# A change to a kernel

A Trainium2 kernel in raw Bass. Each change is traced through the code before it is run; then its result is given, and at the end why.

## The inputs

From the reference program:

~~~python
D_MODEL = 1024
BATCH = 1
SEQ = 1024
DEPTH = 1
EXPAND = 2
D_INNER = EXPAND * D_MODEL
D_CONV = D_INNER // 2
D_RET = D_INNER - D_CONV
RET_HEADS = 4
RET_QK_DIM = 256
RET_V_DIM = D_RET // RET_HEADS
CONV_WIDTH = 31
CHUNK = 128
ROPE_BASE = 10000.0
NORM_EPS = 1e-6
N_IN = 3 * D_CONV + 2 * RET_HEADS * RET_QK_DIM + 2 * D_RET
_first_inputs = first_inputs
_narrow_inputs = first_inputs
CHUNK_2 = 64
D_MIX = D_MODEL
HEAD_DIM = 64
GROUP_W = D_MIX // 4
A_GROUPS = GROUP_W // HEAD_DIM
A_BLOCK = 128
B_HEADS = GROUP_W // HEAD_DIM
B_PREV_CHUNKS = 8
B_BAND = (B_PREV_CHUNKS + 1) * CHUNK_2
REL_CLIP = 128
C_HEADS = GROUP_W // HEAD_DIM
IDX_HEADS = 8
IDX_DIM = 64
TOPK_MAX = 256
Q_BLOCK = 128
T5_BUCKETS = 32
T5_MAX_DIST = 128
N_MEM = 256
M_HEADS = GROUP_W // HEAD_DIM
DEEPNORM_ALPHA = (2 * DEPTH) ** 0.25
DEEPNORM_BETA = (8 * DEPTH) ** -0.25
LN_EPS = 1e-5
D_IN = sum(SPLITS)
_first_inputs_2 = second_inputs
_narrow_inputs_2 = second_inputs
CHUNK_3 = 64
D_FF = 2816
def setup_inputs(seed=0):
    out = dict(first_inputs(seed))
    for name, value in second_inputs(seed + 1).items():
        if name != "x":
            out[name + "_2"] = value
    for name, value in third_inputs(seed + 2).items():
        if name != "x":
            out[name + "_3"] = value
    return out
def setup_inputs(seed=0):
    import zlib
    import numpy as np
    out = dict(_drawn_inputs(seed))
    spreads = {}
    factors = {}
    for name, (base, spread) in spreads.items():
        noise = np.random.default_rng([zlib.crc32(name.encode()), seed]).standard_normal(out[name].shape)
        drawn = base * np.exp(spread * noise) if base else spread * noise
        out[name] = __import__('jax').numpy.asarray(drawn.astype(out[name].dtype))
    for name, factor in factors.items():
        out[name] = (out[name] * factor).astype(out[name].dtype)
    return out
~~~

## The kernel

This version passes the check below. Parts that the changes do not touch are left out, as marked.

~~~python
from contextlib import ExitStack
import numpy as np
import concourse.bass as bass
from concourse import mybir
F32 = mybir.dt.float32
F32R = mybir.dt.float32r
I32 = mybir.dt.int32
ACT = mybir.ActivationFunctionType
ALU = mybir.AluOpType
AXX = mybir.AxisListType.X
P = 128
S = 1024
D = 1024
KT = D // P
TT = S // P
HALF = 512
# ... lines 17 to 25 left out
D_FF = 2816
FT = D_FF // P
# ... lines 28 to 42 left out
class Count:
    def __init__(self, eng, sem):
        self.eng, self.sem, self.n = eng, sem, 0
    def then(self, ins):
        self.n += 1
        ins.then_inc(self.sem, 1)
        self.eng.wait_ge(self.sem, self.n)
    def mark(self, ins):
        self.n += 1
        ins.then_inc(self.sem, 1)
    def settle(self):
        self.eng.wait_ge(self.sem, self.n)
def bcast(ap, offset, n, reps=P):
    return bass.AP(ap.tensor, offset, [[0, reps], [1, n]])
def build(nc, a, out):
    top = ExitStack()
    held = []
    def sem(name):
        held.append(nc.alloc_semaphore(name))
        return held[-1]
# ... lines 63 to 66 left out
    def at(kb, name, shape, dt=F32):
        size = 4 * int(np.prod(shape[1:]))
        assert kb * 1024 + size <= 206 * 1024, (name, kb, size)
        return nc.alloc_sbuf_tensor_at(name, shape, dt, offset=17 * 1024 + int(kb * 1024))
    with top:
# ... lines 72 to 76 left out
        eps5 = at(4.125, "eps5", [P, 1])
        ones_col = at(4.1875, "ones_col", [P, 1])
        wt = at(5, "wt", [P, 2, KT, P])
        pair = [top.enter_context(nc.psum_tensor(f"pair{i}", [P, 2, HALF], F32)) for i in range(4)]
# ... lines 81 to 83 left out
        def flat(pr):
            return pr[:, :, :].rearrange("p a b -> p (a b)")
# ... lines 86 to 115 left out
        with nc.Block() as block:
            @block.sync
            def _(sp):
                sp.dma_start(cols[:], a["cols"]).then_inc(consts_in, 16)
                sp.dma_start(ident[:], a["ident"]).then_inc(consts_in, 16)
                sp.dma_start(adab[:], bcast(a["ada_b"], 0, 3 * D)).then_inc(consts_in, 16)
                for k in range(KT):
                    if k >= 3:
                        sp.wait_ge(ada_used, k - 2)
                    sp.dma_start(ada[:, k % 3, :], a["ada_w"][k * P:(k + 1) * P, :]).then_inc(ada_in[k % 3], 16)
                first_tiles(sp, a["w_conv"], 0, glu_w)
            @block.scalar
            def _(act):
                act.dma_start(x_sb[:], a["x"].rearrange("(t p) d -> p t d", p=P)).then_inc(x_in, 16)
                act.wait_ge(consts_in, 48)
                nc.scalar.activation(cact[:], col("c"), ACT.Silu).then_inc(cact_done, 1)
                act.wait_ge(x_in, 16)
                for t in range(TT):
                    if t:
                        act.wait_ge(ss_done, t)
                    nc.scalar.activation(junk[:], x_sb[:, t, :], ACT.Square,
                                         accum_out=ss[:, t:t + 1]).then_inc(ss_done, 1)
                act.wait_ge(ss_done, TT)
                act.wait_ge(eps_set, 1)
                nc.scalar.activation(rstd[:], ss[:], ACT.Sqrt, bias=eps6[:], scale=1.0 / D).then_inc(std_done, 1)
                act.wait_ge(diag_done, 1)
                for k in range(KT):
                    act.wait_ge(xt_done, k + 1)
                    if k >= 2:
                        act.wait_ge(u_lo_ok, k - 1)
                    nc.scalar.activation(u_raw[:, k % 2, :], flat(pair[(3 + k) % 4]), ACT.Identity,
                                         bias=msum[:, k:k + 1], scale=g1[:, k:k + 1]).then_inc(xt_free, 1)
            @block.vector
            def _(dve):
                chain = Count(dve, dve1)
# ... lines 151 to 184 left out
            def _(pe):
                for k in range(KT):
                    pe.wait_ge(cb_done, KT)
                    pe.wait_ge(ada_in[k % 3], 16 * (k // 3 + 1))
                    for n in range(6):
                        last = nc.tensor.matmul(pair[n // 2][:, n % 2, :], cb[:, k, :],
                                                ada[:, k % 3, n * HALF:(n + 1) * HALF],
                                                start=(k == 0), stop=(k == KT - 1))
                    if k < KT - 1:
                        last.then_inc(ada_used, 1)
                last.then_inc(mod_done, 1)
                pe.wait_ge(xn_done, TT)
                pe.wait_ge(consts_in, 48)
                for k in range(KT):
                    if k == 1:
                        pe.wait_ge(diag_done, 1)
                    if k >= 4:
                        pe.wait_ge(xt_free, k - 3)
                    for t in range(TT):
                        last = nc.tensor.transpose(pair[(3 + k) % 4][:, t // 4, (t % 4) * P:(t % 4 + 1) * P],
                                                   x_sb[:, t, k * P:(k + 1) * P], ident[:])
                    last.then_inc(xt_done, 1)
# ... lines 207 to 224 left out
        def split_tiles(pool, parts, n, ready, hi_ok, split, used, base):
            w_hi, w_lo = parts
# ... lines 227 to 236 left out
        def products(bank, w, x, k, n_k, first=True, last=True):
# ... lines 238 to 422 left out
        def first_vector(dve):
# ... lines 424 to 458 left out
            def deviation():
                dve.wait_ge(std_ok, 1)
                nc.vector.reciprocal(inv[:], inv[:]).then_inc(inv_ok, 1)
# ... lines 462 to 703 left out
        def ret_vector(dve):
            chain = Count(dve, ret_dve)
# ... lines 706 to 769 left out
        def project_out(tag, lhs, w_tile, w_order, w_loads, res_src, xt, tmp, small, g_bc, b_bc, g_src, b_src, dst,
# ... lines 771 to 802 left out
            def run_tensor(pe, tail=()):
# ... lines 804 to 811 left out
                def product(n, k, t, h):
                    bank = pair[t % 2][:, h, :]
# ... lines 814 to 881 left out
            def run_vector(dve):
                chain = Count(dve, own)
# ... lines 884 to 976 left out
        def out_sync(sp):
# ... lines 978 to 981 left out
            def residual(t):
                sp.dma_start(xo[t % 3][:], a["x"][t * P:(t + 1) * P, :]).then_inc(res_in[t % 3], 16)
            def store(t):
                sp.wait_ge(h_ok, t + 1)
                sp.dma_start(h2[t * P:(t + 1) * P, :], xo[t % 3][:]).then_inc(h2_out[t % 3], 16)
# ... lines 987 to 1114 left out
        def out_vector(dve):
            def add(j, t):
# ... lines 1117 to 1301 left out
        def mix_tensor(pe):
            def row_projection(step, n):
                c0, c1 = row_columns(n)
                pe.wait_ge(row_lo, step + 1)
                for t in range(TT):
# ... lines 1307 to 1309 left out
                    bank = row_bank(j)[:, 0:c1 - c0]
# ... lines 1311 to 1442 left out
        def mix_vector(dve):
            chain = Count(dve, a_own)
            ROWS_AT = [2, 4, 5, 6, 7, 9, 10, 11]
            def row_low(step, n):
                dve.wait_ge(row_hi, step + 1)
                nc.vector.tensor_tensor(w_row[n][2][:], w_row[n][1][:], w_row[n][0][:].bitcast(F32),
                                        ALU.subtract).then_inc(row_lo, 1)
            def row_evacuation(step, t):
# ... lines 1451 to 1453 left out
                nc.vector.tensor_tensor(row2[:, t, c0:c1], row_bank(j)[:, 0:c1 - c0], b_row[:, c0:c1],
                                        ALU.add).then_inc(row_ok, 1)
# ... lines 1456 to 1469 left out
            def gate_norm():
# ... lines 1471 to 1473 left out
                for t in range(TT):
                    nc.vector.scalar_tensor_tensor(row2[:, t, 0:MEM], row2[:, t, 0:MEM], rva[:, t:t + 1], a_b_bc[:],
                                                   ALU.mult, ALU.add).then_inc(a_v_ok, 1)
            def gate_product(c):
# ... lines 1478 to 1480 left out
                nc.vector.tensor_tensor(u, flat(pair[c]), u, ALU.mult).then_inc(a_mul, 1)
# ... lines 1482 to 1502 left out
            for n, (t, g) in enumerate(logits):
# ... lines 1504 to 1509 left out
                else:
                    dve.wait_ge(acc_ok, n)
                    nc.vector.scalar_tensor_tensor(sc, relu[:, n % 2, 0:w], iws[:, t, g:g + 1], sc, ALU.mult,
                                                   ALU.add).then_inc(acc_ok, 1)
# ... lines 1514 to 1525 left out
            nc.vector.tensor_scalar(thr, found, TOPK - 0.5, 1.0, ALU.is_ge, ALU.subtract).then_inc(thr_ok, 1)
# ... lines 1527 to 1553 left out
            nc.vector.tensor_scalar(room, found, -1.0, float(TOPK), ALU.mult, ALU.add).then_inc(tie_step, 1)
            for n in range(TIES_AHEAD):
                tie_operation(dve, n)
        def tie_operation(dve, n):
# ... lines 1558 to 1563 left out
            elif i == 1:
                nc.vector.tensor_tensor_scan(out=x, data0=ones_col[:].broadcast_to([P, (t + 1) * P]), data1=x, initial=0.0,
                                             op0=ALU.mult, op1=ALU.add).then_inc(tie_step, 1)
# ... lines 1567 to 1572 left out
            else:
                nc.vector.tensor_scalar(sc, sc, 1.0, -NEG, ALU.subtract, ALU.mult).then_inc(tie_step, 1)
# ... lines 1575 to 1604 left out
        for n in range(N_ITEMS):
            tiles = width(n) // P
# ... lines 1607 to 1643 left out
        def attend_tensor(pe):
            def scores(n):
                g, t, p = at_items[n]
                first, _ = g["span"](t)
# ... lines 1648 to 1663 left out
            def transposes(n):
                for u in units_of[n]:
                    _, hh, k0, count = units[u]
# ... lines 1667 to 1674 left out
            def values(n):
                g, t, p = at_items[n]
                first, tiles = g["span"](t)
# ... lines 1678 to 1698 left out
        def attend_scalar(act):
            def exponent(n, hh):
# ... lines 1701 to 1705 left out
                nc.scalar.activation(s_, s_ if g["bias"] else score_view(n, hh), ACT.Exp,
                                     bias=nmax[:, n % 2 * 2 + hh:n % 2 * 2 + hh + 1],
                                     accum_out=sums[:, n % 4 * 2 + hh:n % 4 * 2 + hh + 1]).then_inc(ex_ok, 1)
            def copies(n, hh):
                for u in units_of[n]:
                    _, h_, k0, count = units[u]
# ... lines 1712 to 1716 left out
                    nc.scalar.activation(at_items[n][0]["pt"][:, n % 2 * 2 + hh, k0 * P:(k0 + count) * P],
                                         t_bank[u % 2][:, 0:count * P], ACT.Copy).then_inc(pt_ok, 1)
# ... lines 1719 to 1724 left out
        def attend_vector(dve):
            def maxima(n, hh):
# ... lines 1727 to 1734 left out
                else:
                    if n >= 2:
                        dve.wait_ge(attr_mm, last_unit[n - 2])
                    bias, mask = g["bias"](2 * p + hh, t, w), g["mask"](t)
                    if mask is None:
                        nc.vector.tensor_tensor_reduce(out=s_, in0=p_, in1=bias, scale=1.0, scalar=LOWEST,
                                                       op0=ALU.add, op1=ALU.max, accum_out=m_).then_inc(maxed, 1)
                        dve.wait_ge(maxed, biased[n] + hh + 1)
                        dve.sem_inc(drained, 1)
                    else:
                        nc.vector.tensor_tensor(s_, p_, bias, ALU.add).then_inc(drained, 1)
                        dve.wait_ge(drained, biased[n] + hh + 1)
                        dve.wait_ge(tie_step, 1 + 6 * (t - 1))
                        nc.vector.tensor_tensor_reduce(out=s_, in0=s_, in1=mask, scale=1.0, scalar=LOWEST,
                                                       op0=ALU.add, op1=ALU.max, accum_out=m_).then_inc(maxed, 1)
                    dve.wait_ge(maxed, biased[n] + hh + 1)
                    nc.vector.tensor_scalar(nmax[:, i:i + 1], m_, -1.0, None, ALU.mult).then_inc(sc_max, 1)
            def reciprocals(n):
# ... lines 1753 to 1756 left out
                nc.vector.reciprocal(rsum[:, at0:at0 + 2], sums[:, at0:at0 + 2]).then_inc(inv_sums, 1)
                dve.wait_ge(inv_sums, n + 1)
                nc.vector.tensor_copy(sums_rep[:, n % 2, :, :], rsum[:, at0:at0 + 2].rearrange(
                    "p (h o) -> p h o", o=1).broadcast_to([P, 2, 64])).then_inc(rs_ok, 1)
            def mix(n):
                g, t, p = at_items[n]
                tok = slice(t * P, (t + 1) * P)
# ... lines 1764 to 1790 left out
        with nc.Block() as block:
            @block.sync
            def _(sp):
                first_sync(sp)
                ret_sync(sp)
                out_sync(sp)
                mix_sync(sp)
                attend_sync(sp)
            @block.tensor
            def _(pe):
                first_tensor(pe)
                ret_tensor(pe)
                out_tensor(pe)
                mix_tensor(pe)
                attend_tensor(pe)
            @block.scalar
            def _(act):
                first_scalar(act)
                ret_scalar(act)
                out_scalar(act)
                mix_scalar(act)
                attend_scalar(act)
            @block.vector
            def _(dve):
                first_vector(dve)
                ret_vector(dve)
                out_vector(dve)
                mix_vector(dve)
                attend_vector(dve)
            @block.gpsimd
            def _(pool):
                ret_gpsimd(pool)
                mix_gpsimd(pool)
# ... lines 1824 to 1830 left out
        def first_of_third(sp):
            for n in range(2):
                sp.dma_start(wt[:, n, :, :], w3_tile(n).rearrange("p (k c) -> p k c", k=KT)).then_inc(p3_w[n], 16)
        h3 = nc.dram_tensor("h3", (S, D), F32, kind="Internal").ap()
        ALPHA = float(2.0 ** 0.25)
        second_out = project_out("out2", lambda k, t: mixedT[:, k, t * P:(t + 1) * P], lambda k: w_o2[:, k, :],
# ... lines 1837 to 1840 left out
                    bias=(at(169, "bo2", [P, D]), a["b_out2"]),
# ... lines 1842 to 1886 left out
        def items_in(w):
            first = PER_TILE * (w - FIRST_WINDOW) + LOOK
# ... lines 1889 to 1913 left out
        with nc.Block() as block:
            @block.sync
            def _(sp):
                second_out[0](sp)
                sp.wait_ge(second_mm, TT)
                for n in range(2, N_J3):
                    if n >= 3:
                        sp.wait_ge(tile3_mm, n - 2)
                    src = w3_tile(n).rearrange("p (k c) -> p k c", k=KT) if n < N_T3 else a["w_i3"][:, n - N_T3, :]
                    sp.dma_start(p3_raw[n % 3] if n < N_T3 else raw_slot(n), src).then_inc(p3_w[n % 3], 16)
                sp.wait_ge(i_mm, TT)
                for k in (0, 2):
                    sp.dma_start(w_o3[:, k:k + 2, :], a["w_out3"][:, k:k + 2, :]).then_inc(wo3_early, 16)
            @block.gpsimd
            def _(pool):
                def low(n):
                    pool.wait_ge(w3_hi, n + 1)
                    nc.gpsimd.tensor_tensor(half_slot3(p3_lo[n % 3], n), raw_slot(n),
                                            half_slot3(p3_hi(n), n).bitcast(F32), ALU.subtract).then_inc(w3_lo, 1)
# ... lines 1933 to 1955 left out
            def _(pe):
                def level(n):
# ... lines 1958 to 1960 left out
                    bank = pair[2 + n % 2]
# ... lines 1962 to 1973 left out
                    for c in range(TT):
                        tok = slice(c * P, (c + 1) * P)
# ... lines 1976 to 2041 left out
                for c in range(TT):
                    tok = slice(c * P, (c + 1) * P)
# ... lines 2044 to 2065 left out
            def _(act):
                def high(n):
# ... lines 2068 to 2072 left out
                    nc.scalar.activation(half_slot3(p3_hi(n), n), raw_slot(n), ACT.Copy).then_inc(w3_hi, 1)
# ... lines 2074 to 2088 left out
                def rows(n):
# ... lines 2090 to 2092 left out
                    nc.scalar.activation(decay(n), flat(pair[2 + n % 2]), ACT.Copy).then_inc(rows_ok, 1)
# ... lines 2094 to 2099 left out
                for w in range(N_T3):
# ... lines 2101 to 2113 left out
                    nc.scalar.activation(p3[:, P3_ORDER[w], :], flat(p3_pair(w)),
                                         (ACT.Copy, ACT.Silu, ACT.Sigmoid, ACT.Silu)[P3_ORDER[w] // 4]).then_inc(p3_out, 1)
# ... lines 2116 to 2118 left out
                for i, t in enumerate(I_ORDER):
                    if t % 2 == 0:
                        act.wait_ge(i_mm, i + 1)
                        nc.scalar.activation(vi[:, t, :], pair[t // 2][:, t % 2, :], ACT.Copy).then_inc(i_out, 1)
                for c in range(TT):
# ... lines 2124 to 2131 left out
                    nc.scalar.activation(sd3, ms3, ACT.Sqrt, bias=eps6[:], scale=1.0 / P).then_inc(sd3_ok, 1)
# ... lines 2133 to 2137 left out
            def _(dve):
# ... lines 2139 to 2169 left out
                def forget(h):
                    f = p3[:, FT3 + h, :]
                    dve.wait_ge(p3_out, 6 + 2 * h)
                    nc.vector.tensor_scalar(f, f, lbs[:, 6, h:h + 1], lbs[:, 5, h:h + 1], ALU.mult,
                                            ALU.add).then_inc(forget_ok, 1)
# ... lines 2175 to 2177 left out
                    nc.vector.tensor_scalar(kT3[:, h % 2, :], f, -1.0, 1.0, ALU.mult, ALU.add).then_inc(forget_ok, 1)
                def cumulate(h):
                    f = p3[:, FT3 + h, :]
                    dve.wait_ge(ln_ok, h + 1)
                    for c in range(TT):
                        last = nc.vector.tensor_tensor_scan(out=f[:, c * P:(c + 1) * P],
                                                            data0=ones_col[:].broadcast_to([P, P]),
                                                            data1=f[:, c * P:(c + 1) * P], initial=0.0,
                                                            op0=ALU.mult, op1=ALU.add)
                    last.then_inc(cum_ok, 1)
                    dve.wait_ge(cum_ok, h + 1)
                def difference(n):
# ... lines 2190 to 2198 left out
                    nc.vector.tensor_tensor(e, b, b[:, :, m - 1:m].broadcast_to([P, S // size, size]),
                                            ALU.subtract).then_inc(diff_ok, 1)
# ... lines 2201 to 2212 left out
                def merge(n):
# ... lines 2214 to 2219 left out
                    if kind == "diag":
                        nc.vector.copy_predicated(score[:, h, :].rearrange("p (c s) -> p c s", s=P),
                                                  masks[:, 0:1, :].broadcast_to([P, TT, P]),
                                                  flat(pair[2 + n % 2]).rearrange("p (c s) -> p c s", s=P))\
# ... lines 2224 to 2228 left out
                    nc.vector.copy_predicated(to, m_.broadcast_to([P, TT, 64 // m, m]),
# ... lines 2230 to 2246 left out
                for i, t in enumerate(I_ORDER):
# ... lines 2248 to 2250 left out
                chain = Count(dve, own3)
                chain.then(nc.vector.memset(state3[:], 0.0))
                dve.wait_ge(el_ok, HEADS)
                def gate(c):
                    dve.wait_ge(ot3_mm, c + 1)
                    tok = slice(c * P, (c + 1) * P)
                    nc.vector.scalar_tensor_tensor(y3T[:, 4:8, tok],
                                                   pair[2][:, 0, :].rearrange("p (h s) -> p h s", s=P),
                                                   col("hgrn_gnorm"), p3[:, GT:GT + HEADS, tok], ALU.mult,
                                                   ALU.mult).then_inc(y3_ok, 1)
                for c in range(TT):
                    if c < TT - 1:
                        dve.wait_ge(st3_mm, c + 1)
                        dve.wait_ge(o3_mm, c + 1)
                        for h in range(HEADS):
                            nc.vector.scalar_tensor_tensor(state3[:, h, :], state3[:, h, :], elast[:, h, c:c + 1],
                                                           pair[1][:, 0, h * P:(h + 1) * P], ALU.mult,
                                                           ALU.add).then_inc(st3_ok, 1)
                    dve.wait_ge(sd3_ok, c + 1)
                    chain.then(nc.vector.reciprocal(rs3, sd3))
# ... lines 2271 to 2280 left out
        h4 = nc.dram_tensor("h4", (S, D), F32, kind="Internal").ap()
        up_w = [sem(f"up_w{s}") for s in range(2)]
        third_out = project_out("out3", lambda k, t: y3T[:, k, t * P:(t + 1) * P], lambda k: w_o3[:, k, :],
                    list(range(KT)), [(w_o3[:, k:k + 2, :], a["w_out3"][:, k:k + 2, :], k) for k in (4, 6)], h3,
                    at(148, "xt3", [P, 2, D]), None, at(160, "small6", [P, 32]), at(161, "lg3", [P, D]),
                    at(165, "lb3", [P, D]), a["ln1_g"], a["ln1_b"], h4, hT=h4T, alpha=ALPHA,
                    prefetch=lambda sp: first_tiles(sp, a["w_up"], 0, up_w), early=(wo3_early, 32),
                    split={"raw": y3T, "x": (h4T[0], at(84, "y3_lo", [P, KT, S], F32R)),
                           "w": (at(169, "w_o3_hi", [P, KT, D], F32R), at(116, "w_o3_lo", [P, KT, D], F32R))})
        gT = at(80, "gT", [P, FT, S])
        ua = at(168, "ua", [P, 4, S])
        up_parts = (at(184, "up_hi", [P, 2, KT, P], F32R), at(192, "up_lo", [P, 2, KT, P], F32R))
        up_first = [[at(kb, f"up_{name}{i}", [P, KT, P], F32R)[:] for kb, name in pl]
                    for i, pl in enumerate((((156, "hi"), (80, "lo")), ((201, "hi"), (9, "lo"))))]
        up_pairs = (3, 0, 1, 2)
        third_mm, third_stored = third_out[4:]
# ... lines 2297 to 2302 stand in the diff
                third_out[0](sp)
                for n in (2, 3):
                    sp.wait_ge(*((up_split, 3) if n == 2 else (up_mm, 4)))
                    sp.dma_start(wt[:, n % 2, :, :], a["w_up"][n, :, :].rearrange("p (k c) -> p k c", k=KT))\
                        .then_inc(up_w[n % 2], 16)
                load_tiles(sp, a["w_up"], 4, 2 * FT - 4, up_w, up_split, 4)
                sp.wait_ge(up_split, 2 + 2 * FT)
# ... lines 2310 to 2315 stand in the diff
                for n in range(4):
                    w_hi, w_lo = up_first[n] if n < 2 else [x[:, n % 2, :, :] for x in up_parts]
                    pool.wait_ge(up_w[n % 2], 16 * (n // 2 + 1))
                    if n >= 2:
                        pool.wait_ge(third_mm, TT)
                    nc.gpsimd.tensor_tensor(w_hi, wt[:, n % 2, :, :], ones_col[:].rearrange(
                        "p (a b) -> p a b", b=1).broadcast_to([P, KT, P]), ALU.mult).then_inc(up_hi, 1)
# ... lines 2323 to 2328 stand in the diff
                def up_half(n, h):
                    w = up_first[n] if n < 2 else [x[:, n % 2, :, :] for x in up_parts]
                    for k in range(KT):
                        last = products(pair[up_pairs[n]][:, h, :], [x[:, k, :] for x in w],
                                        [x[:, k, h * HALF:(h + 1) * HALF] for x in h4T], k, KT)
                    if h:
                        last.then_inc(up_mm, 1)
                def first_tokens(pe):
                    for n in range(2):
                        pe.wait_ge(up_split, n + 3)
                        up_half(n, 0)
                def last_tokens(pe):
                    for n in range(2):
                        up_half(n, 1)
                third_out[1](pe, tail=(first_tokens, last_tokens))
                for n in (2, 3):
                    pe.wait_ge(up_split, n + 3)
# ... lines 2346 to 2351 stand in the diff
                third_out[2](act)
                act.sem_inc(gelu_ok, 1)
                with act.Fori(0, FT // 2) as i:
                    for j in range(4):
                        act.wait_ge(up_mm, i * 4 + (j + 3))
                        act.wait_ge(g_ok, i * 2 + (j // 2 + 1))
                        nc.scalar.activation(ua[:, j, :], flat(pair[up_pairs[j]]), ACT.Identity,
                                             bias=cols[:, bass.ds(i * 4 + (b0 + j), 1)],
                                             scale=cols[:, bass.ds(i * 4 + (w0 + 4 * FT + j), 1)]).then_inc(lin_ok, 1)
                        if j % 2:
# ... lines 2362 to 2367 stand in the diff
                third_out[3](dve)
# ... lines 2369 to 2375 stand in the diff
                                                       cols[:, bass.ds(i * 4 + (w0 + 2 * FT + j), 1)], ua[:, j, 1:],
                                                       ALU.mult, ALU.add).then_inc(cv_step, 1)
                        dve.wait_ge(cv_step, i * 4 + (j + 1))
                        nc.vector.scalar_tensor_tensor(ua[:, j, 2:], flat(pair[up_pairs[j]])[:, 0:S - 2],
                                                       cols[:, bass.ds(i * 4 + (w0 + j), 1)], ua[:, j, 2:],
# ... lines 2381 to 2520 stand in the diff
    large = 8 + (np.log(nf / np.float32(8)) / np.float32(np.log(16.0)) * np.float32(8)).astype(np.int32)
    return np.where(rel > 0, 16, 0) + np.where(n < 8, n, np.minimum(large, 15))
def tiled(w):
    k, n = w.shape
    return np.ascontiguousarray(w.reshape(k // P, P, n // P, P).transpose(2, 1, 0, 3)).reshape(n // P, P, k)
def rows(w):
    k, n = w.shape
    return np.ascontiguousarray(w.reshape(k // P, P, n).transpose(1, 0, 2))
def columns(v):
    return v.reshape(-1, P).T
def shape_constants():
# ... lines 2532 to 2547 left out
    return {
        "ident": np.eye(P, dtype=f), "cosT": np.cos(theta).astype(f), "sinT": np.sin(theta).astype(f),
        "ret_mask": mask.astype(f), "qk_dec": np.concatenate([qdec, kdec], 1).astype(f),
        "levels": lev, "pool_inv": np.ascontiguousarray(np.broadcast_to(inv[None], (P, 4, 16))),
    }
def layout(x):
# ... lines 2554 to 2564 left out
    up = np.arange(2 * FT).reshape(2, FT).T.reshape(-1)
    rel_c = t5_bucket(np.arange(S) - (S - P) - q_pos)
    packed = {
# ... lines 2568 to 2574 left out
        "conv_w_3": x["conv_w_3"][0].reshape(3, 2 * FT, P)[:, up].transpose(2, 0, 1).reshape(P, -1),
        "conv_b_3": columns(x["conv_b_3"][0])[:, up],
    }
    sent = {
        "cols": np.concatenate([packed[n] for n, _ in COLUMNS], axis=1),
# ... lines 2580 to 2592 left out
        "w_up": tiled(x["w_up_3"][0])[up], "w_down": rows(x["w_down_3"][0]),
        "ln2_g": x["ln2_g_3"], "ln2_b": x["ln2_b_3"],
# ... lines 2595 to 2608 left out
~~~

## The check

Each version is built for the chip and then run in the instruction-level simulator with its race detector on. The run must end, and the outputs must be finite and agree with the reference within bounds. A version can fail by a data race, a semaphore race, a deadlock, NaN or inf, wrong values, a read of memory that it has not written, or a refusal by the build. The simulator fills memory that was never written with NaN and refuses most reads of bytes that still belong to an earlier tile.

## Change 1, to the kernel above

~~~diff
--- before.py
+++ after.py
@@ -2297,6 +2297,211 @@
         dn_w = [sem(f"dn_w{s}") for s in range(2)]
         up_mm, lin_ok, up_free, gelu_ok, g_ok, cv_step, up_hi, up_split = (sem(x) for x in (
             "up_mm", "lin_ok", "up_free", "gelu_ok", "g_ok", "cv_step", "up_hi_ok", "up_split"))
+        NG = TT // 2
+        TAPER = 4
+        N_DN = 2 * FT
+        dn_parts = (at(16, "dn_hi", [P, 2, KT, P], F32R), at(24, "dn_lo", [P, 2, KT, P], F32R))
+        g_parts = (at(32, "g_hi", [P, 2, HALF], F32R), at(36, "g_lo", [P, 2, HALF], F32R))
+        dn_first = [[at(kb, f"dn_{name}_first{s}", [P, KT, P], F32R)[:] for kb, name in pl]
+                    for s, pl in enumerate((((200, "hi"), (164, "lo")), ((184, "hi"), (192, "lo"))))]
+        g_first = [at(kb, f"g_{name}_first", [P, HALF], F32R)[:] for kb, name in ((204, "hi"), (13, "lo"))]
+        dn_taper = (at(184, "dn_hi_taper", [P, TAPER, KT, P], F32R), at(168, "dn_lo_taper", [P, TAPER, KT, P], F32R))
+        g_taper = [[at(80 + 4 * (TAPER * part + j), f"g_taper{part}{j}", [P, HALF], F32R)[:] for j in range(TAPER)]
+                   for part in range(2)]
+        xd = at(40, "xd", [P, TT, D])
+        lg_d = at(72, "lg_d", [P, D])
+        lb_d = at(76, "lb_d", [P, D])
+        small7 = at(204, "small7", [P, 96])
+        st_d = small7[:, 0:48].rearrange("p (t h s) -> p t h s", t=NG, s=6)
+        mv_d = small7[:, 48:56].rearrange("p (t s) -> p t s", s=2)
+        sd_d, rv_d = small7[:, 56:60], small7[:, 60:64]
+        dn_hi_ok, dn_lo_ok, dn_used, dn_mm, dn_res, dn_vec = (sem(x) for x in (
+            "dn_hi_ok", "dn_lo_ok", "dn_used", "dn_mm", "dn_res", "dn_vec"))
+        xd_in = [sem(f"xd_in{g}") for g in range(2)]
+        dn_var, dn_sd, dn_own, dn_h, dn_out = (sem(x) for x in ("dn_var", "dn_sd", "dn_own", "dn_h", "dn_out"))
+        def g_half(n, g):
+            return gT[:, n, g * HALF:(g + 1) * HALF]
+        def down_sync(sp):
+            def residual(g):
+                for t in range(g * NG, (g + 1) * NG):
+                    sp.dma_start(xd[:, t, :], h4[t * P:(t + 1) * P, :]).then_inc(xd_in[g], 16)
+            def store(t):
+                sp.wait_ge(dn_h, t + 1)
+                sp.dma_start(out[t * P:(t + 1) * P, :], xd[:, t, :]).then_inc(dn_out, 16)
+            for n in range(2, N_DN):
+                sp.wait_ge(dn_lo_ok, 2 * n - 3)
+                sp.dma_start(wt[:, n % 2, :, :], a["w_down"][:, n % FT, :].rearrange("p (k c) -> p k c", k=KT))\
+                    .then_inc(dn_w[n % 2], 16)
+                if n in (8, FT):
+                    residual(0 if n == 8 else 1)
+                if n >= FT + 10 and n % 2 == 0 and (n - FT - 10) // 2 < NG:
+                    store((n - FT - 10) // 2)
+            for t in range(NG, TT):
+                store(t)
+            sp.wait_ge(dn_out, 16 * TT)
+        def down_scalar(act):
+            act.dma_start(lg_d[:], bcast(a["ln2_g"], 0, D)).then_inc(dn_vec, 16)
+            act.dma_start(lb_d[:], bcast(a["ln2_b"], 0, D)).then_inc(dn_vec, 16)
+            def high_parts(g, i):
+                for s in range(2):
+                    act.wait_ge(dn_w[s], i * 16 + (g * FT // 2 + 1) * 16)
+                    act.wait_ge(dn_used, i * 2 + (g * FT + s + 1))
+                    nc.scalar.activation(dn_parts[0][:, s, :, :], wt[:, s, :, :], ACT.Copy).then_inc(dn_hi_ok, 1)
+                    nc.scalar.activation(g_parts[0][:, s, :], gT[:, bass.ds(i * 2 + s, 1), g * HALF:(g + 1) * HALF]
+                                         .rearrange("p o s -> p (o s)"), ACT.Copy).then_inc(dn_hi_ok, 1)
+            def deviations(first, last):
+                act.wait_ge(dn_var, 1 if first < NG else first - NG + 2)
+                nc.scalar.activation(sd_d[:, first % NG:first % NG + last - first],
+                                     mv_d[:, first % NG:first % NG + last - first, 1], ACT.Sqrt,
+                                     bias=eps5[:]).then_inc(dn_sd, 1)
+            act.wait_ge(g_ok, 2 + FT)
+            with act.Fori(1, FT // 2) as i:
+                high_parts(0, i)
+            with act.Fori(0, 3) as i:
+                high_parts(1, i)
+            deviations(0, NG)
+            with act.Fori(3, FT // 2 - TAPER // 2) as i:
+                high_parts(1, i)
+            for j in range(TAPER):
+                n = N_DN - TAPER + j
+                act.wait_ge(dn_w[n % 2], 16 * (n // 2 + 1))
+                act.wait_ge(dn_used, n - 1 if n < N_DN - TAPER + 2 else N_DN - TAPER + 1)
+                nc.scalar.activation(dn_taper[0][:, j, :, :], wt[:, n % 2, :, :], ACT.Copy).then_inc(dn_hi_ok, 1)
+                nc.scalar.activation(g_taper[0][j], g_half(n % FT, 1), ACT.Copy).then_inc(dn_hi_ok, 1)
+            for t in range(NG, TT):
+                deviations(t, t + 1)
+        def down_gpsimd(pool):
+            ones = ones_col[:].rearrange("p (a b) -> p a b", b=1).broadcast_to([P, KT, P])
+            for s in range(2):
+                w_hi, w_lo = dn_first[s]
+                g_hi, g_lo = g_first if s == 0 else [x[:, 1, :] for x in g_parts]
+                pool.wait_ge(dn_w[s], 16)
+                if s:
+                    pool.wait_ge(up_mm, 2 + 2 * FT - 1)
+                nc.gpsimd.tensor_tensor(w_hi, wt[:, s, :, :], ones, ALU.mult).then_inc(dn_hi_ok, 1)
+                pool.wait_ge(dn_hi_ok, 2 * s + 1)
+                nc.gpsimd.tensor_tensor(w_lo, wt[:, s, :, :], w_hi.bitcast(F32), ALU.subtract).then_inc(dn_lo_ok, 1)
+                pool.wait_ge(g_ok, 2 + s + 1)
+                if s:
+                    pool.wait_ge(up_mm, 2 + 2 * FT)
+                nc.gpsimd.tensor_tensor(g_hi, g_half(s, 0), ones_col[:].broadcast_to([P, HALF]),
+                                        ALU.mult).then_inc(dn_hi_ok, 1)
+                pool.wait_ge(dn_hi_ok, 2 * s + 2)
+                nc.gpsimd.tensor_tensor(g_lo, g_half(s, 0), g_hi.bitcast(F32), ALU.subtract).then_inc(dn_lo_ok, 1)
+            for g, first, last in ((0, 1, FT // 2), (1, 0, FT // 2 - TAPER // 2)):
+                with pool.Fori(first, last) as i:
+                    for s in range(2):
+                        pool.wait_ge(dn_hi_ok, i * 4 + (g * 2 * FT + 2 * s + 2))
+                        nc.gpsimd.tensor_tensor(dn_parts[1][:, s, :, :], wt[:, s, :, :],
+                                                dn_parts[0][:, s, :, :].bitcast(F32),
+                                                ALU.subtract).then_inc(dn_lo_ok, 1)
+                        nc.gpsimd.tensor_tensor(g_parts[1][:, s, :],
+                                                gT[:, bass.ds(i * 2 + s, 1), g * HALF:(g + 1) * HALF]
+                                                .rearrange("p o s -> p (o s)"),
+                                                g_parts[0][:, s, :].bitcast(F32),
+                                                ALU.subtract).then_inc(dn_lo_ok, 1)
+            for j in range(TAPER):
+                n = N_DN - TAPER + j
+                pool.wait_ge(dn_hi_ok, 2 * n + 2)
+                nc.gpsimd.tensor_tensor(dn_taper[1][:, j, :, :], wt[:, n % 2, :, :], dn_taper[0][:, j, :, :].bitcast(F32),
+                                        ALU.subtract).then_inc(dn_lo_ok, 1)
+                nc.gpsimd.tensor_tensor(g_taper[1][j], g_half(n % FT, 1), g_taper[0][j].bitcast(F32),
+                                        ALU.subtract).then_inc(dn_lo_ok, 1)
+        def down_tensor(pe):
+            pe.sem_inc(dn_used, 2)
+            def token_tile(t, w, x, start, stop):
+                tok = slice(t * P, (t + 1) * P)
+                for h in range(2):
+                    bank = pair[t][:, h, :]
+                    w_ = [v[:, 4 * h:4 * h + 4, :].rearrange("p a b -> p (a b)") for v in w]
+                    nc.tensor.matmul(bank, x[0][:, tok], w_[0], start=start, stop=False)
+                    nc.tensor.matmul(bank, x[0][:, tok], w_[1], start=False, stop=False)
+                    last = nc.tensor.matmul(bank, x[1][:, tok], w_[0], start=False, stop=stop)
+                return last
+            def steps(g, i, first, last_):
+                for s in range(2):
+                    pe.wait_ge(dn_lo_ok, i * 4 + (g * 2 * FT + 2 * s + 2))
+                    for t in range(NG):
+                        if g and first and s == 0:
+                            pe.wait_ge(dn_res, t + 1)
+                        end = last_ and s == 1
+                        last = token_tile(t, [x[:, s, :, :] for x in dn_parts], [x[:, s, :] for x in g_parts],
+                                          first and s == 0, end)
+                        if end:
+                            last.then_inc(dn_mm, 1)
+                    if end:
+                        pe.wait_ge(dn_mm, (g + 1) * NG)
+                        pe.sem_inc(dn_used, 1)
+                    else:
+                        last.then_inc(dn_used, 1)
+            for s in range(2):
+                pe.wait_ge(dn_lo_ok, 2 * s + 2)
+                for t in up_pairs:
+                    if s == 0:
+                        pe.wait_ge(up_free, 4 + 2 * FT - 3 + up_pairs.index(t))
+                    last = token_tile(t, dn_first[s], g_first if s == 0 else [x[:, 1, :] for x in g_parts], s == 0, False)
+                last.then_inc(dn_used, 1)
+            with pe.Fori(1, FT // 2 - 1) as i:
+                steps(0, i, False, False)
+            steps(0, FT // 2 - 1, False, True)
+            steps(1, 0, True, False)
+            with pe.Fori(1, FT // 2 - TAPER // 2) as i:
+                steps(1, i, False, False)
+            for t in range(NG):
+                for j in range(TAPER):
+                    if t == 0:
+                        pe.wait_ge(dn_lo_ok, 2 * (N_DN - TAPER + j) + 2)
+                    last = token_tile(t, [x[:, j, :, :] for x in dn_taper], [x[j] for x in g_taper], False, j == TAPER - 1)
+                last.then_inc(dn_mm, 1)
+        def down_vector(dve):
+            chain = Count(dve, dn_own)
+            def residual(t):
+                dve.wait_ge(dn_mm, t + 1)
+                nc.vector.scalar_tensor_tensor(xd[:, t, :], xd[:, t, :], ALPHA, flat(pair[t % NG]), ALU.mult,
+                                               ALU.add).then_inc(dn_res, 1)
+            def statistics(t):
+                dve.wait_ge(dn_res, t + 1)
+                for h in range(2):
+                    chain.mark(nc.vector.bn_stats(st_d[:, t % NG, h, :], xd[:, t, h * HALF:(h + 1) * HALF]))
+            def mean_variance(t):
+                return nc.vector.bn_aggr(mv_d[:, t % NG, :], st_d[:, t % NG, :, :].rearrange("p h s -> p (h s)"))
+            def centre(t):
+                chain.mark(nc.vector.scalar_tensor_tensor(xd[:, t, :], xd[:, t, :], mv_d[:, t % NG, 0:1],
+                                                          lg_d[:], ALU.subtract, ALU.mult))
+            def offset(t):
+                nc.vector.scalar_tensor_tensor(xd[:, t, :], xd[:, t, :], rv_d[:, t % NG:t % NG + 1], lb_d[:],
+                                               ALU.mult, ALU.add).then_inc(dn_h, 1)
+            dve.wait_ge(xd_in[0], 16 * NG)
+            for t in range(NG):
+                residual(t)
+            for t in range(NG):
+                statistics(t)
+            chain.settle()
+            for t in range(NG):
+                last = mean_variance(t)
+            last.then_inc(dn_var, 1)
+            dve.wait_ge(dn_var, 1)
+            dve.wait_ge(dn_vec, 32)
+            for t in range(NG):
+                centre(t)
+            dve.wait_ge(dn_sd, 1)
+            chain.mark(nc.vector.reciprocal(rv_d, sd_d))
+            chain.settle()
+            for t in range(NG):
+                offset(t)
+            dve.wait_ge(xd_in[1], 16 * NG)
+            dve.wait_ge(dn_h, NG)
+            for t in range(NG, TT):
+                residual(t)
+                statistics(t)
+                chain.settle()
+                mean_variance(t).then_inc(dn_var, 1)
+                dve.wait_ge(dn_var, t - NG + 2)
+                centre(t)
+                dve.wait_ge(dn_sd, t - NG + 2)
+                chain.mark(nc.vector.reciprocal(rv_d[:, t % NG:t % NG + 1], sd_d[:, t % NG:t % NG + 1]))
+                chain.settle()
+                offset(t)
         with nc.Block() as block:
             @block.sync
             def _(sp):
@@ -2310,6 +2515,7 @@
                 for n in range(2):
                     sp.dma_start(wt[:, n, :, :], a["w_down"][:, n, :].rearrange("p (k c) -> p k c", k=KT))\
                         .then_inc(dn_w[n], 16)
+                down_sync(sp)
             @block.gpsimd
             def _(pool):
                 pool.sem_inc(up_split, 2)
@@ -2323,6 +2529,7 @@
                     pool.wait_ge(up_hi, n + 1)
                     nc.gpsimd.tensor_tensor(w_lo, wt[:, n % 2, :, :], w_hi.bitcast(F32), ALU.subtract).then_inc(up_split, 1)
                 split_tiles(pool, up_parts, 2 * FT - 4, up_w, up_hi, up_split, up_mm, 4)
+                down_gpsimd(pool)
             @block.tensor
             def _(pe):
                 pe.sem_inc(up_mm, 2)
@@ -2346,6 +2553,7 @@
                     for h in range(2):
                         up_half(n, h)
                 multiply_split(pe, up_parts, h4T, 2 * FT - 4, up_split, up_mm, up_free, 4, 4, pairs=up_pairs)
+                down_tensor(pe)
             @block.scalar
             def _(act):
                 w0, b0 = COL["conv_w_3"][0], COL["conv_b_3"][0]
@@ -2362,6 +2570,7 @@
                             act.wait_ge(up_free, i * 4 + (4 + j))
                             nc.scalar.activation(ua[:, j - 1, :], ua[:, j - 1, :],
                                                  ACT.Gelu_apprx_tanh).then_inc(gelu_ok, 1)
+                down_scalar(act)
             @block.vector
             def _(dve):
                 w0 = COL["conv_w_3"][0]
@@ -2369,7 +2578,7 @@
                 dve.wait_ge(third_stored, 16 * TT)
                 dve.sem_inc(up_free, 4)
                 dve.sem_inc(g_ok, 2)
-                with dve.Fori(0, FT // 2) as i:
+                def gated_pair(i, closing=False):
                     for j in range(4):
                         dve.wait_ge(lin_ok, i * 4 + (j + 1))
                         nc.vector.scalar_tensor_tensor(ua[:, j, 1:], flat(pair[up_pairs[j]])[:, 0:S - 1],
@@ -2381,140 +2590,15 @@
                                                        ALU.mult, ALU.add).then_inc(up_free, 1)
                         if j % 2:
                             dve.wait_ge(up_free, i * 4 + (j + 5))
+                            if closing and j == 3:
+                                dve.wait_ge(dn_used, 3)
                             dve.wait_ge(gelu_ok, i * 2 + (j // 2 + 2))
                             nc.vector.tensor_tensor(gT[:, bass.ds(i * 2 + j // 2, 1), :].rearrange("p o s -> p (o s)"),
                                                     ua[:, j - 1, :], ua[:, j, :], ALU.mult).then_inc(g_ok, 1)
-        NG = TT // 2
-        dn_parts = (at(16, "dn_hi", [P, 2, KT, P], F32R), at(24, "dn_lo", [P, 2, KT, P], F32R))
-        g_parts = (at(32, "g_hi", [P, 2, HALF], F32R), at(36, "g_lo", [P, 2, HALF], F32R))
-        xd = at(40, "xd", [P, TT, D])
-        lg_d = at(72, "lg_d", [P, D])
-        lb_d = at(76, "lb_d", [P, D])
-        small7 = at(168, "small7", [P, 96])
-        st_d = small7[:, 0:48].rearrange("p (t h s) -> p t h s", t=NG, s=6)
-        mv_d = small7[:, 48:56].rearrange("p (t s) -> p t s", s=2)
-        sd_d, rv_d = small7[:, 56:60], small7[:, 60:64]
-        dn_hi_ok, dn_lo_ok, dn_used, dn_mm, dn_res, dn_vec = (sem(x) for x in (
-            "dn_hi_ok", "dn_lo_ok", "dn_used", "dn_mm", "dn_res", "dn_vec"))
-        xd_in = [sem(f"xd_in{g}") for g in range(2)]
-        dn_var, dn_sd, dn_own, dn_h, dn_out = (sem(x) for x in ("dn_var", "dn_sd", "dn_own", "dn_h", "dn_out"))
-        with nc.Block() as block:
-            @block.sync
-            def _(sp):
-                def residual(g):
-                    for t in range(g * NG, (g + 1) * NG):
-                        sp.dma_start(xd[:, t, :], h4[t * P:(t + 1) * P, :]).then_inc(xd_in[g], 16)
-                def store(t):
-                    sp.wait_ge(dn_h, t + 1)
-                    sp.dma_start(out[t * P:(t + 1) * P, :], xd[:, t, :]).then_inc(dn_out, 16)
-                for n in range(2, 2 * FT):
-                    sp.wait_ge(dn_lo_ok, 2 * n - 3)
-                    sp.dma_start(wt[:, n % 2, :, :], a["w_down"][:, n % FT, :].rearrange("p (k c) -> p k c", k=KT))\
-                        .then_inc(dn_w[n % 2], 16)
-                    if n in (8, FT):
-                        residual(0 if n == 8 else 1)
-                    if n >= FT + 10 and n % 2 == 0 and (n - FT - 10) // 2 < NG:
-                        store((n - FT - 10) // 2)
-                for t in range(NG, TT):
-                    store(t)
-                sp.wait_ge(dn_out, 16 * TT)
-            @block.scalar
-            def _(act):
-                act.dma_start(lg_d[:], bcast(a["ln2_g"], 0, D)).then_inc(dn_vec, 16)
-                act.dma_start(lb_d[:], bcast(a["ln2_b"], 0, D)).then_inc(dn_vec, 16)
-                def high_parts(g, i):
-                    for s in range(2):
-                        act.wait_ge(dn_w[s], i * 16 + (g * FT // 2 + 1) * 16)
-                        act.wait_ge(dn_used, i * 2 + (g * FT + s + 1))
-                        nc.scalar.activation(dn_parts[0][:, s, :, :], wt[:, s, :, :], ACT.Copy).then_inc(dn_hi_ok, 1)
-                        nc.scalar.activation(g_parts[0][:, s, :], gT[:, bass.ds(i * 2 + s, 1), g * HALF:(g + 1) * HALF]
-                                             .rearrange("p o s -> p (o s)"), ACT.Copy).then_inc(dn_hi_ok, 1)
-                def deviation(g):
-                    act.wait_ge(dn_var, g + 1)
-                    nc.scalar.activation(sd_d, mv_d[:, :, 1], ACT.Sqrt, bias=eps5[:]).then_inc(dn_sd, 1)
-                with act.Fori(0, FT // 2) as i:
-                    high_parts(0, i)
-                with act.Fori(0, 3) as i:
-                    high_parts(1, i)
-                deviation(0)
-                with act.Fori(3, FT // 2) as i:
-                    high_parts(1, i)
-                deviation(1)
-            @block.gpsimd
-            def _(pool):
-                for g in range(2):
-                    with pool.Fori(0, FT // 2) as i:
-                        for s in range(2):
-                            pool.wait_ge(dn_hi_ok, i * 4 + (g * 2 * FT + 2 * s + 2))
-                            nc.gpsimd.tensor_tensor(dn_parts[1][:, s, :, :], wt[:, s, :, :],
-                                                    dn_parts[0][:, s, :, :].bitcast(F32),
-                                                    ALU.subtract).then_inc(dn_lo_ok, 1)
-                            nc.gpsimd.tensor_tensor(g_parts[1][:, s, :],
-                                                    gT[:, bass.ds(i * 2 + s, 1), g * HALF:(g + 1) * HALF]
-                                                    .rearrange("p o s -> p (o s)"),
-                                                    g_parts[0][:, s, :].bitcast(F32),
-                                                    ALU.subtract).then_inc(dn_lo_ok, 1)
-            @block.tensor
-            def _(pe):
-                pe.sem_inc(dn_used, 2)
-                def steps(g, i, first, last_):
-                    for s in range(2):
-                        pe.wait_ge(dn_lo_ok, i * 4 + (g * 2 * FT + 2 * s + 2))
-                        for t in range(NG):
-                            if g and first and s == 0:
-                                pe.wait_ge(dn_res, t + 1)
-                            for h in range(2):
-                                tok = slice(t * P, (t + 1) * P)
-                                bank = pair[t][:, h, :]
-                                w = [x[:, s, 4 * h:4 * h + 4, :].rearrange("p a b -> p (a b)") for x in dn_parts]
-                                x = [x[:, s, tok] for x in g_parts]
-                                end = last_ and s == 1
-                                nc.tensor.matmul(bank, x[0], w[0], start=first and s == 0, stop=False)
-                                nc.tensor.matmul(bank, x[0], w[1], start=False, stop=False)
-                                last = nc.tensor.matmul(bank, x[1], w[0], start=False, stop=end)
-                            if end:
-                                last.then_inc(dn_mm, 1)
-                        if end:
-                            pe.wait_ge(dn_mm, (g + 1) * NG)
-                            pe.sem_inc(dn_used, 1)
-                        else:
-                            last.then_inc(dn_used, 1)
-                for g in range(2):
-                    steps(g, 0, True, False)
-                    with pe.Fori(1, FT // 2 - 1) as i:
-                        steps(g, i, False, False)
-                    steps(g, FT // 2 - 1, False, True)
-            @block.vector
-            def _(dve):
-                chain = Count(dve, dn_own)
-                for g in range(2):
-                    tiles = range(g * NG, (g + 1) * NG)
-                    dve.wait_ge(xd_in[g], 16 * NG)
-                    for t in tiles:
-                        dve.wait_ge(dn_mm, t + 1)
-                        nc.vector.scalar_tensor_tensor(xd[:, t, :], xd[:, t, :], ALPHA, flat(pair[t % NG]), ALU.mult,
-                                                       ALU.add).then_inc(dn_res, 1)
-                    for t in tiles:
-                        dve.wait_ge(dn_res, t + 1)
-                        for h in range(2):
-                            chain.mark(nc.vector.bn_stats(st_d[:, t % NG, h, :], xd[:, t, h * HALF:(h + 1) * HALF]))
-                    chain.settle()
-                    if g:
-                        dve.wait_ge(dn_sd, g)
-                    for t in tiles:
-                        last = nc.vector.bn_aggr(mv_d[:, t % NG, :], st_d[:, t % NG, :, :].rearrange("p h s -> p (h s)"))
-                    last.then_inc(dn_var, 1)
-                    dve.wait_ge(dn_var, g + 1)
-                    dve.wait_ge(dn_vec, 32)
-                    for t in tiles:
-                        chain.mark(nc.vector.scalar_tensor_tensor(xd[:, t, :], xd[:, t, :], mv_d[:, t % NG, 0:1],
-                                                                  lg_d[:], ALU.subtract, ALU.mult))
-                    dve.wait_ge(dn_sd, g + 1)
-                    chain.mark(nc.vector.reciprocal(rv_d, sd_d))
-                    chain.settle()
-                    for t in tiles:
-                        nc.vector.scalar_tensor_tensor(xd[:, t, :], xd[:, t, :], rv_d[:, t % NG:t % NG + 1], lb_d[:],
-                                                       ALU.mult, ALU.add).then_inc(dn_h, 1)
+                with dve.Fori(0, FT // 2 - 1) as i:
+                    gated_pair(i)
+                gated_pair(FT // 2 - 1, closing=True)
+                down_vector(dve)
 def t5_bucket(rel):
     n = np.abs(rel)
     nf = np.maximum(n, 1).astype(np.float32)
~~~

### Trace

1. Inventory, in diff order.
   - Definitions move up. New: `dn_first` (200, 164, 184, 192 KiB), `g_first` (204, 13), `dn_taper` (184, 168), `g_taper` (80 plus 4 KiB steps). `small7` moves to 204.
   - The down phase becomes `down_sync/scalar/gpsimd/tensor/vector`, called in the up block, so the block boundary between the phases is gone.
   - Down steps 0 and 1 have both parts made by pool. Steps 2 to 39 keep the slots, and steps 40 to 43 use the taper.
   - `gated_pair(10, closing=True)` adds a wait on `dn_used` 3. Group 1 statistics run per tile.

2. Space. `g_first` hi ends at 204+2 = 206 KiB, exactly the asserted limit. `small7` is 384 bytes. `dn_taper` hi is 184..200 and lo 168..184. gT is 80..168 with 4 KiB per slot, so `dn_first[0]` lo at 164..168 is gT[21]. What lies at 13..15 and 205..206 is in lines left out.

3. Does pool overwrite live bytes in gT[21]? gT[21] is written only by the closing product, after `dve.wait_ge(dn_used, 3)`. `dn_used` is 2 from `sem_inc` and reaches 3 at the last matmul of step 0, the only reader of that lo part. Closed.

4. Can that wait deadlock? Step 0 needs `dn_lo_ok` 2 and `up_free` 45, 46, 47, 48 for pairs 3, 0, 1, 2. Tile 40 frees pair 3 at 45, and tile 43 frees pair 2 at 48. DVE reaches the closing wait after `up_free` 48, and pool's part needs `dn_w[0]` 16 and `g_ok` 3. No cycle appears.

5. Step 1 operands. Hi at 184..188 and lo at 192..196 are slot 0 of `up_parts`, last read by tile 42. `up_mm` starts at 2, so 2+44-1 = 45 means tile 42 is done. `g_parts` slot 1 is written after `up_mm` 46. Step 0 hi at 200..204 crosses `up_first` hi of tile 1 (201..205), whose reader was finished when `wt` slot 1 was reloaded after `up_mm` 4. Closed.

6. Scalar's DMAs into 72..80 follow its last loop wait `up_mm` 10*4+6 = 46, so every up matmul is done. The place of `h4T` is not printed, but no up operand is read after 46.

7. `wt` reuse. Load n waits for `dn_lo_ok` 2n-3: n=2 waits for 1 (w_lo of step 0), n=3 for 3, n=43 for 83 (w_lo of step 41). Each is the weight difference of step n-2, after the high part read it. Closed.

8. Increments of `dn_hi_ok`. Before the change only scalar incremented it. Now pool increments for steps 0 and 1 (`w_hi` to 1, `g_hi` to 2, `w_hi` to 3, `g_hi` to 4) and scalar from step 2 on. Pool waits on its own counts: `pool.wait_ge(dn_hi_ok, 2 * s + 1)` is 3 and `2 * s + 2` is 4 for s=1. Must scalar's first increment follow pool's fourth?

9. Scalar's waits before that increment, i=1, s=0:
   - `g_ok` 24: the closing product, which follows `dn_used` 3, `up_free` and `gelu_ok`.
   - `dn_w[0]` 32: the load of n=2, which follows `dn_lo_ok` 1.
   - `dn_used` 1*2+0+1 = 3: the end of PE step 0, which follows `dn_lo_ok` 2 and `up_free` 48.

   None of these reaches pool's s=1 work. That work raises `dn_hi_ok` to 3 and 4 and `dn_lo_ok` to 3 and 4, and the first consumer of `dn_lo_ok` 4 is PE step 1, which gives `dn_used` 4. Scalar asks for 4 only at s=1, after two increments at s=0.

10. The permitted schedule: pool finishes step 0 (`dn_hi_ok` 2, `dn_lo_ok` 2) and is slow on step 1's `w_hi`. PE finishes step 0, DVE finishes the last product, and scalar copies `dn_parts[0][:, 0]` and takes `dn_hi_ok` to 3. Pool's wait for 3 is then met by scalar's increment instead of its own, while `w_hi` may be unfinished. The wait for 4 has the same fault. The page "GPSIMD Engine Reference" of the Trainium skill says consecutive Pool instructions are no barrier between the Q7 cores, so queue order does not replace the completion wait. On likely timing pool's fourth increment lands first: it needs about one operation after `up_mm` 46, while scalar needs evacuation, matmuls and the product. That is timing only.

11. Other counts. The pool loop waits 2n+2 for step n: 6 at n=2, and 82 at n=39. `dn_used` is 3+k after step k. Taper n=42 waits for 41, meaning step 38 done, and the PE loop ends at step 39 with 42. No cycle. `g_taper` occupies the first halves of gT[0..7], dead after group 0, while the taper reads second halves of gT[18..21]. Taper lo at 168..184 is old `ua`, last read before `g_ok` 24.

12. PSUM. Step 0 starts each of eight banks with `start=True`. Group 1 starts after `dn_res` t+1. Taper tile t finishes its own pair and raises `dn_mm` to 5..8, and DVE reads only that pair. The Trainium skill's TensorE page states that matmuls complete in program order, so an increment on the last one covers earlier ones. Closed.

13. Vector tail. For t=4, `dn_var` 2 pairs with scalar's `first - NG + 2` = 2 and `dn_sd` 2. `wait_ge(dn_h, NG)` protects `rv_d`, and `chain.settle()` stands between centre and offset. `small7` at 204 is first written after `dn_mm` 4, long after step 0 read `g_first` hi. Closed.

14. Weighing. Data placement, slot counts and PSUM hand-overs close. The open place is `dn_hi_ok`: two engines increment it, and pool's waits for 3 and 4 can be met by scalar's step 2 increments. The missing order exists on every schedule even where timing hides it, so a detector that works by ordering should name it on reaching the hand-over. A detector that looks only at actual times would let it through. The forecast is a semaphore race on `dn_hi_ok`.

Verdict before the run: it fails with a semaphore race (chance of passing: 36 in 100).

### Result

The version failed with a semaphore race.

~~~text
SemaphoreRace: Activation (I-19205) increments semaphore 188:dn_hi_ok from 4 to 5 and is not ordered after Pool (I-17663)'s wait for it >= 3, which can be met by Pool (I-17661) (incremented it to 3) and also by this update: on hardware the wait may pass after either.
~~~

## Trying a fix

Steps 8 to 10 found this fault. The message's Activation increment of `dn_hi_ok` from 4 to 5 is scalar's first for step 2. Pool's wait for 3 belongs to its step 1 `w_hi`. The repair here orders scalar after that wait and the wait for 4. Waiting for `dn_lo_ok` 4 does both.

~~~diff
--- before.py
+++ after.py
@@ -2356,4 +2356,5 @@
                                      bias=eps5[:]).then_inc(dn_sd, 1)
             act.wait_ge(g_ok, 2 + FT)
+            act.wait_ge(dn_lo_ok, 4)
             with act.Fori(1, FT // 2) as i:
                 high_parts(0, i)
~~~

Only pool raises `dn_lo_ok`, and its fourth increment follows pool's waits for `dn_hi_ok` 3 and 4, so every scalar increment now follows both. Pool reaches that count from `dn_w`, `up_mm` 46 and `g_ok` 4, none of which needs scalar's down phase, so no cycle arises. Space and counts stay the same. The remaining risk is a second fault hidden behind the first, perhaps over bytes placed by left-out lines such as 13 to 15 KiB. Chance of passing: 85 in 100.

The patched version passed the check.

The run confirms that the added wait on `dn_lo_ok` 4 closes the reported race and uncovers no other fault in the simulator; the patched version was not run on a chip. It cures the fault but gives up an overlap: scalar's step 2 copies no longer run beside pool's step 1. Waiting for `dn_hi_ok` 4 at the same place would give the missing order without waiting for the last `g_lo`. The forecast's remark on 13 to 15 KiB rests on left-out lines.

## Why change 1 failed

A wait for at least a count tolerates an increment it did not count if that increment is ordered after the wait, or after the increments the wait counted; scalar's first increment here was ordered after neither. That rule comes from how the check orders semaphore updates. Before the change scalar alone raised the count, in its own order, so no second producer existed.

Chip harm is unclear. An early pass would start `w_lo` with `w_hi` unfinished, but both use the same partitions, and the GPSIMD page of the Trainium skill warns of partitions that a different core wrote.

The trace in hindsight. The forecast was right. Steps 8 and 9 decided it.

Step 11 is false at "82 at n=39": the wait is 8*4 + (44 + 2 + 2) = 80, which is 2n+2. Its finding of no cycle stands.

Step 10 overreaches at "so queue order does not replace the completion wait". The cited page warns of partitions that a different core wrote, while `w_hi` and `w_lo` use the same ones.

The message settles step 14's doubt: the reported increment came after Pool's own and was still rejected, so order and not timing counted. Step 2 left the contents of 13..15 and 205..206 open, and step 6 the place of `h4T`. The patched version moves no buffer and passed the simulator.

To carry over. When a second engine starts to increment a semaphore that already has a counting producer, check for each wait on it that every increment of the other engine which the wait does not count is ordered after that wait or after the increments it counted, even where likely timing puts it later.
